# A change to a kernel

A Trainium2 kernel in raw Bass. Each change is traced through the code before it is run; then its result is given, and at the end why.

## The inputs

From the reference program:

~~~python
D_MODEL = 1024
BATCH = 1
SEQ = 256
DEPTH = 2
DEC_BATCH = 8
DEC_SEQ = 8
PAST_LEN = 1024
PAGE_SIZE = 128
N_EVEN = (DEPTH + 1) // 2
N_ODD = DEPTH // 2
D_A = D_MODEL // 2
DH_A = 64
H_A = D_A // DH_A
R_DECAY = 64
R_ICLR = 64
R_GATE = 128
A_PROJ = 3 * D_A + R_DECAY + R_ICLR + R_GATE
GN_EPS = 64e-5
D_B = D_MODEL // 2
H_B = 4
C_B = D_B // H_B
CHUNK = 128
D_C = D_MODEL // 2
H_C = 8
DH_C = D_C // H_C
CONV_W = 4
LRU_C = 8.0
D_D = D_MODEL // 2
H_D = 8
DH_D = D_D // H_D
DILATED = ((128, 1), (512, 4), (2048, 16))
WINDOW_MAX = 2048
ATT_BLOCK = 128
N_BUCKETS = 32
BUCKET_MAX_DIST = WINDOW_MAX
NEG_BIG = -1e30
N_GROUPS = 4
EXP_PER_GROUP = 4
N_EXPERTS = N_GROUPS * EXP_PER_GROUP
TOP_K_INNER = 2
D_EXPERT = 512
NORM_EPS = 1e-6
kernel_name = 'hybrid_rwkv7_gmlp_rglru_dilated_hmoe_step'
~~~

The reference program's inputs, by name, type and shape:

~~~text
x_prompt: float32 [1, 256, 1024]
x_sample: float32 [8, 8, 1024]
state_wkv: float32 [1, 8, 8, 64, 64]
state_shift: float32 [1, 8, 1792]
state_conv: float32 [1, 8, 3, 512]
state_rglru: float32 [1, 8, 512]
cache_k: float32 [1, 8, 1024, 8, 64]
cache_v: float32 [1, 8, 1024, 8, 64]
norm_mix: float32 [2, 1024]
norm_ffn: float32 [2, 1024]
norm_final: float32 [1024]
w_in_even: float32 [1, 1024, 2816]
w_out_even: float32 [1, 1024, 1024]
shift_mu: float32 [1, 1792]
decay_w0: float32 [1, 512]
decay_up: float32 [1, 64, 512]
iclr_a0: float32 [1, 512]
iclr_up: float32 [1, 64, 512]
gate_up: float32 [1, 128, 512]
key_k: float32 [1, 512]
key_a: float32 [1, 512]
bonus_r_k: float32 [1, 8, 64]
lnx_g: float32 [1, 512]
lnx_b: float32 [1, 512]
sgu_norm_g: float32 [1, 512]
sgu_norm_b: float32 [1, 512]
sgu_w: float32 [1, 4, 128, 128]
sgu_b: float32 [1, 4, 128]
w_in_odd: float32 [1, 1024, 2560]
w_out_odd: float32 [1, 1024, 1024]
conv_w: float32 [1, 4, 512]
conv_b: float32 [1, 512]
rgate_w: float32 [1, 8, 64, 64]
rgate_b: float32 [1, 512]
igate_w: float32 [1, 8, 64, 64]
igate_b: float32 [1, 512]
lru_lambda: float32 [1, 512]
rel_bias: float32 [32, 8]
router_group_w: float32 [2, 1024, 4]
router_group_b: float32 [2, 4]
router_expert_w: float32 [2, 1024, 16]
router_expert_b: float32 [2, 16]
exp_w_gate: float32 [2, 16, 1024, 512]
exp_w_up: float32 [2, 16, 1024, 512]
exp_w_down: float32 [2, 16, 512, 1024]
~~~

## The kernel

This version passes the check below. Parts that the changes do not touch are left out, as marked.

~~~python
from contextlib import ExitStack
import concourse.bass as bass
from concourse import mybir
F32 = mybir.dt.float32
F32R = mybir.dt.float32r
ALU = mybir.AluOpType
ACT = mybir.ActivationFunctionType
AX = mybir.AxisListType.X
P = 128
D = 1024
KT = D // P
TP = 256
# ... lines 13 to 74 left out
def decoder_layers(nc, ins, outs, stop=None):
    with ExitStack() as ctx:
# ... lines 77 to 85 left out
        h_hi = sb("h_hi", [P, KT, T], F32R)
# ... lines 87 to 105 left out
        ps = ctx.enter_context(nc.psum_tensor("ps", [P, 8, 512], F32))
# ... lines 107 to 196 left out
        def tile_product(eng, bank, slot, m, x_hi, x_lo):
            hi, lo = (v(slot).rearrange("p (m k n) -> p m k n", m=2, k=KT) for v in (hi_slot, lo_slot))
            for k in range(KT):
                eng.matmul(ps[:, bank, 0:T], hi[:, m, k, :], x_hi[:, k, :], start=(k == 0), stop=False)
                eng.matmul(ps[:, bank, 0:T], hi[:, m, k, :], x_lo[:, k, :], start=False, stop=False)
                mm = eng.matmul(ps[:, bank, 0:T], lo[:, m, k, :], x_hi[:, k, :], start=False, stop=(k == KT - 1))
# ... lines 203 to 205 left out
        def norm_act(eng, i, split, ready=None, between=None):
# ... lines 207 to 216 left out
        def norm_split_hi(eng, i):
            for q in range(2):
                eng.wait_ge(S("norm_h"), KT * i + 4 * (q + 1))
                eng.activation(h_hi[:, 4 * q:4 * q + 4, :], h32[:, 4 * q:4 * q + 4, :], ACT.Copy).then_inc(S("norm_hi"), 1)
# ... lines 221 to 234 left out
        def norm_split_lo(eng, i):
            for q in range(2):
                eng.wait_ge(S("norm_hi"), 2 * i + q + 1)
                eng.tensor_tensor(h_lo[:, 4 * q:4 * q + 4, :], h32[:, 4 * q:4 * q + 4, :],
                                  h_hi[:, 4 * q:4 * q + 4, :], ALU.subtract).then_inc(S("norm_lo"), 1)
        def half_product(eng, bank, slot, m, x_hi, x_lo, k0, start, stop):
            hi, lo = (v(slot).rearrange("p (k n) -> p k n", k=4) for v in (hi_slot, lo_slot))
            cols = slice(P * m, P * m + P)
            for k in range(4):
                eng.matmul(ps[:, bank, 0:T], hi[:, k, cols], x_hi[:, k0 + k, :], start=(start and k == 0), stop=False)
                eng.matmul(ps[:, bank, 0:T], hi[:, k, cols], x_lo[:, k0 + k, :], start=False, stop=False)
                mm = eng.matmul(ps[:, bank, 0:T], lo[:, k, cols], x_hi[:, k0 + k, :], start=False, stop=(stop and k == 3))
            return mm
        def dense_products(eng, at):
            def chunk_ready(c, it):
                eng.wait_ge(S("w_lo_made"), c + 1 + (0 if it is None else EXPERT_CHUNKS * it))
            def gate(c, e, it=None):
                more = 0 if it is None else HT * it
                for half in range(2):
                    chunk_ready(c + half, it)
                    for m in range(HT):
                        if e and half == 0:
                            eng.wait_ge(S("silu_made"), HT * (e - 1) + m + 1 + more)
                        mm = half_product(eng, m, (c - at + half) % 2, m, h_hi, h_lo, 4 * half, half == 0, half == 1)
                        mm.then_inc(S("tile_done"), 1)
            def up(c, e, it=None):
                more = 0 if it is None else 2 * HT * it
                for half in range(2):
                    chunk_ready(c + half, it)
                    for m in range(HT):
                        if e % NE and half == 0:
                            eng.wait_ge(S("down_added"), 2 * HT * e - 3 + m + more)
                        mm = half_product(eng, 4 + m, (c - at + half) % 2, m, h_hi, h_lo, 4 * half, half == 0, half == 1)
# ... lines 268 to 375 left out
        def dense_split_hi(eng, at, c, it=None):
# ... lines 377 to 380 left out
        def dense_split_lo(eng, at, c, it=None):
# ... lines 382 to 531 left out
        x_hi, x_lo = (v[:, :, :].rearrange("p a b -> p (a b)")[:, 0:2 * D].rearrange("p (r k n) -> p r k n", r=2, k=KT) for v in (h_hi, h_lo))
# ... lines 533 to 539 left out
        def sorted_pe(eng, layer, at):
            e0 = NE * layer
            def product(c, q, bank, between=None):
                xh, xl = x_hi[:, q % 2], x_lo[:, q % 2]
                for n in range(2):
# ... lines 545 to 547 left out
                    out = ps[:, bank, :]
# ... lines 549 to 731 left out
        def project_pe(eng, n, at, chunks, free=None):
            for i in range(2 * chunks):
# ... lines 734 to 738 left out
                mm = tile_product(eng, i % 8, W_SLOT[c], i % 2, h_hi, h_lo)
# ... lines 740 to 759 left out
        def mix0_act(eng):
# ... lines 761 to 802 left out
            eng.activation(h_hi[:, 4:8, :], gu, ACT.Copy).then_inc(S("y_hi"), 1)
# ... lines 804 to 819 left out
            eng.activation(h_hi[:, 0:4, :], s1, ACT.Copy).then_inc(S("y_hi"), 1)
        def mix0_dve(eng):
# ... lines 822 to 873 left out
            eng.tensor_tensor(h_lo[:, 4:8, :], gu, h_hi[:, 4:8, :], ALU.subtract).then_inc(S("y_lo"), 1)
# ... lines 875 to 916 left out
            eng.tensor_tensor(h_lo[:, 0:4, :], s1, h_hi[:, 0:4, :], ALU.subtract).then_inc(S("y_lo"), 1)
# ... lines 918 to 923 left out
            eng.wait_ge(S("in0_taken"), 2 * IN0_CHUNKS)
            eng.wait_ge(S("lora_in"), 2)
            for j in range(HT):
                eng.matmul(ps[:, j, 0:T], lora[0:64, 0, P * j:P * j + P], xs[0:64, 12, :], start=True, stop=True).then_inc(S("lora_done"), 1)
            for j in range(HT):
                eng.matmul(ps[:, 4 + j, 0:T], lora[64:128, 0, P * j:P * j + P], xs[64:128, 12, :], start=True, stop=True).then_inc(S("lora_done"), 1)
            eng.wait_ge(S("decay_sig"), HT)
            for j in range(HT):
                mm = eng.matmul(ps[:, 0, 0:T], ones, gv[:, j, :], start=(j == 0), stop=(j == HT - 1))
            mm.then_inc(S("sgu_sums"), 1)
            eng.wait_ge(S("mix0_vector"), MIX0_VECTOR["sgu_sq"])
            for j in range(HT):
                mm = eng.matmul(ps[:, 1, 0:T], ones, sq_gv[:, j, :], start=(j == 0), stop=(j == HT - 1))
            mm.then_inc(S("sgu_sums"), 1)
            eng.wait_ge(S("vn_made"), 1)
            eng.wait_ge(S("iclr_made"), HT)
            for i, (a, b) in enumerate(((0, 128), (128, 256), (256, 320))):
                for j in range(HT):
                    mm = eng.transpose(ps[0:b - a, 2 + i, P * j:P * j + P], gv[:, j, a:b], ident)
                mm.then_inc(S("vn_turned"), 1)
            eng.wait_ge(S("mix0_vector"), MIX0_VECTOR["sgu_masked"])
            eng.wait_ge(S("vn_tok_made"), 3)
            for j in range(HT):
                for i in range(2):
                    eng.matmul(ps[:, 4 + j, P * i:P * i + P], vn_tok[:, i, P * j:P * j + P], sw[:, j, :], start=True, stop=True)
                eng.matmul(ps[:, 4 + j, TP:T], vn_tok[0:TS, 2, P * j:P * j + P], sw8[:, j, :], start=True, stop=True).then_inc(S("gated_sums"), 1)
            eng.wait_ge(S("mix0_vector"), MIX0_VECTOR["kk_sq"])
            for j in range(HT):
                eng.matmul(ps[:, j, 0:T], head_ones, s5[:, j, :], start=True, stop=True).then_inc(S("head_sums"), 1)
            eng.wait_ge(S("mix0_vector"), MIX0_VECTOR["bonus_in"])
            for j in range(HT):
                eng.matmul(ps[:, j, 0:T], head_ones, s5[:, j, :], start=True, stop=True).then_inc(S("head_sums"), 1)
            eng.wait_ge(S("mix0_vector"), MIX0_VECTOR["wkv_operands"])
            eng.wait_ge(S("mix0_vector"), MIX0_VECTOR["bonus_made"])
            eng.wait_ge(S("y_lo"), 1)
            for g in range(3):
                wkv_group_pe(eng, g)
            eng.wait_ge(S("y_made"), 5)
            eng.wait_ge(S("sample_state"), HT)
            for j in range(HT):
                eng.matmul(ps[:, j, 0:T], head_ones, s1[:, j, :], start=True, stop=True).then_inc(S("head_sums"), 1)
            eng.wait_ge(S("mix0_vector"), MIX0_VECTOR["gn_sq"])
            for j in range(HT):
                eng.matmul(ps[:, 4 + j, 0:T], head_ones, s5[:, j, :], start=True, stop=True).then_inc(S("head_sums"), 1)
            for j in range(HT):
                eng.matmul(ps[:, j, 0:T], lora[:, 1, P * j:P * j + P], xs[:, 13, :], start=True, stop=True).then_inc(S("gate_up"), 1)
            eng.wait_ge(S("y_lo"), 2)
        def heads():
            return [(h, 64 * (h % 2), h // 2, (h % 2) * HT + h // 2) for h in range(8)]
        def pairs_of_heads():
            return [heads()[2 * j:2 * j + 2] for j in range(HT)]
        def parts(g):
            return [(2 * g, 0), (2 * g + 1, 64)] if g < 2 else [(4, 0)]
        def half(bank, par, n=64):
            return ps[:, bank + par, 0:HT * n].rearrange("p (j t) -> p j t", j=HT)
        def wkv_group_pe(eng, g):
            rows = P if g < 2 else 64
            def each(fn):
                for h, ho, j, s in heads():
                    for c, o in parts(g):
                        mm = fn(h, ho, j, s, c, o)
                return mm
            def small(bank, lhs, rhs):
                return each(lambda h, ho, j, s, c, o: eng.matmul(
                    half(bank, h % 2)[o:o + 64, j, :], lhs[o:o + 64, s, :], rhs[o:o + 64, s, :], start=True, stop=True))
            if g:
                eng.wait_ge(S("y_made"), 2 * g)
                eng.wait_ge(S("state_made"), 2 * g + 1)
            each(lambda h, ho, j, s, c, o: eng.matmul(
                half(0, h % 2, 128)[o:o + 64, j, :], s4[ho:ho + 64, j, C * c:C * c + C],
                ar[ho:ho + 64, j, c, :, :].rearrange("p w t -> p (w t)"), start=True, stop=True)).then_inc(S("gram"), 1)
            each(lambda h, ho, j, s, c, o: eng.matmul(
                half(4, h % 2)[o:o + 64, j, :], ar[ho:ho + 64, j, c, 0, :], s4[ho:ho + 64, j, C * c:C * c + C],
                start=True, stop=True)).then_inc(S("gram"), 1)
            each(lambda h, ho, j, s, c, o: eng.matmul(
                half(2, h % 2, 128)[o:o + 64, j, :], K_T[ho:ho + 64, j, C * c:C * c + C],
                ar[ho:ho + 64, j, c, :, :].rearrange("p w t -> p (w t)"), start=True, stop=True)).then_inc(S("gram"), 1)
            a, b = C * parts(g)[0][0], C * parts(g)[0][0] + rows
            for bank, v in ((6, V_T), (7, s4)):
                for j in range(HT):
                    mm = eng.transpose(ps[0:rows, bank, P * j:P * j + P], v[:, j, a:b], ident)
                mm.then_inc(S("turned"), 1)
            n = 3 if g < 2 else 0
            def filler():
                for _ in range(6):
                    eng.matmul(ps[:, 3, 256:512], h_hi[:, 0, 0:P], h_hi[:, 0, 0:256], start=True, stop=True)
            eng.wait_ge(S("diag_made"), g + 1)
            eng.wait_ge(S("gram_kept"), 4 * g + 2)
            small(0, ee, dd).then_inc(S("solve"), 1)
            small(4, dd, ee).then_inc(S("solve"), 1)
            eng.wait_ge(S("gram_kept"), 4 * g + 4)
            for j in range(HT):
                mm = eng.transpose(ps[0:rows, 2, P * j:P * j + P], K_T[:, j, a:b], ident)
            mm.then_inc(S("turned"), 1)
            filler()
            eng.wait_ge(S("tok_kept"), 3 * g + 2)
            base = SOLVES[g]
            eng.wait_ge(S("solve_kept"), base + 1)
            small(0, qq, d2).then_inc(S("solve"), 1)
            small(6, e2, d2).then_inc(S("solve"), 1)
            small(4, d2, qq).then_inc(S("solve"), 1)
            filler()
            eng.wait_ge(S("solve_kept"), base + 2)
            small(0, qq, d2).then_inc(S("solve"), 1)
            small(4, d2, qq).then_inc(S("solve"), 1)
            filler()
            for i, low in enumerate((lo16, lo32, lo64)[:n]):
                eng.wait_ge(S("solve_kept"), base + 3 + 2 * i)
                small(6, low, pp).then_inc(S("solve"), 1)
                filler()
                eng.wait_ge(S("solve_kept"), base + 4 + 2 * i)
                small(0, qq, d2).then_inc(S("solve"), 1)
                if i < 2:
                    small(4, d2, qq).then_inc(S("solve"), 1)
                filler()
            eng.wait_ge(S("solve_kept"), base + 3 + 2 * n)
            eng.wait_ge(S("tok_kept"), 3 * g + 3)
            each(lambda h, ho, j, s, c, o: eng.matmul(
                half(6, h % 2)[o:o + 64, j, :], gk_m[o:o + 64, s, 0:64], v_tok[o:o + 64, h, :], start=True, stop=True)).then_inc(S("akv"), 1)
            eng.wait_ge(S("akv_kept"), g + 1)
            for c, o in parts(g):
                if g < 2:
                    eng.wait_ge(S("state_made"), c + 1)
                    for h, ho, j, s in heads():
                        mm = eng.matmul(half(0, h % 2)[o:o + 64, j, :], ar[ho:ho + 64, j, c, 0, :], state[ho:ho + 64, j, :], start=True, stop=True)
                    mm.then_inc(S("a_s"), 1)
# ... lines 1050 to 1055 stand in the diff
                            for ho in (0, 64):
                                mm = eng.matmul(ps[ho:ho + 64, ho // 64, P * j:P * j + P].rearrange("p (w t) -> p w t", w=2)[:, :, NS * b:NS * b + NS],
                                                swkv[ho:ho + 64, j, b, :], ar[ho:ho + 64, j, c, :, NS * b:NS * b + NS], start=True, stop=True)
                    mm.then_inc(S("sample_s"), 1)
                    eng.wait_ge(S("sample_as_kept"), 1)
# ... lines 1061 to 1070 stand in the diff
                        eng.wait_ge(S("y_made"), c)
                    for pair in pairs_of_heads():
                        for h, ho, j, s in pair:
                            eng.matmul(ps[ho:ho + 64, 2, 64 * j:64 * j + 64], e2[o:o + 64, s, :], gb_m[o:o + 64, s, 64:128], start=True, stop=False)
                        for h, ho, j, s in pair:
                            mm = eng.matmul(ps[ho:ho + 64, 2, 64 * j:64 * j + 64], v_tok[o:o + 64, h, :], gk_m[o:o + 64, s, 64:128],
                                            start=False, stop=True)
                    mm.then_inc(S("y_rest"), 1)
                if g < 2:
                    for pair in pairs_of_heads():
                        for h, ho, j, s in pair:
                            eng.matmul(ps[ho:ho + 64, 3, 64 * j:64 * j + 64], b_tok[o:o + 64, h, :], e2[o:o + 64, s, :], start=True, stop=False)
                        for h, ho, j, s in pair:
                            mm = eng.matmul(ps[ho:ho + 64, 3, 64 * j:64 * j + 64], k_tok[o:o + 64, h, :], v_tok[o:o + 64, h, :],
# ... lines 1085 to 1090 stand in the diff
                        pair = pairs_of_heads()[j]
                        eng.wait_ge(S("qe_made"), 2 * j + 2)
                        eng.wait_ge(S("ve_made"), 2 * j + 2)
                        for h, ho, j, s in pair:
                            eng.matmul(ps[ho:ho + 64, SAMPLE_BANKS[j], :], b_tok[0:64, h, :], qe[h % 4], start=True, stop=False)
                        for h, ho, j, s in pair:
                            mm = eng.matmul(ps[ho:ho + 64, SAMPLE_BANKS[j], :], k_tok[0:64, h, :], ve[h % 4], start=False, stop=True)
                        mm.then_inc(S("sample_add"), 1)
        SOLVES = (0, 9, 18)
        SAMPLE_BANKS = (4, 5, 6, 7)
        d2_full = take(G0 + 2048 + 512 * 4, HT, TS)
        def wkv_group_act(eng, g):
            rows = P if g < 2 else 64
            for i, (bank, to) in enumerate(((6, v_tok), (7, b_tok), (2, k_tok))):
                eng.wait_ge(S("turned"), 3 * g + i + 1)
                eng.activation(to[0:rows, :, :].rearrange("p h v -> p (h v)"), ps[0:rows, bank, :], ACT.Copy).then_inc(S("tok_kept"), 1)
        def wkv_group_dve(eng, g):
            rows = P if g < 2 else 64
            n = 3 if g < 2 else 0
            base = SOLVES[g]
            mask = const("mask_prompt" if g < 2 else "mask_sample", rows)
            over = lambda m, k: m.unsqueeze(1).broadcast_to((rows, HT, k))
            done0 = sum(per_group(i) for i in range(g))
            def kept(ins_):
                ins_.then_inc(S("solve_kept"), 1)
            def wait_solve(k):
                eng.wait_ge(S("solve"), done0 + k)
            sl = lambda v: v[0:rows, :, :]
            q4 = lambda v, par: v[0:rows, HT * par:HT * par + HT, :]
            eng.wait_ge(S("gram"), 3 * g + 1)
            for par in range(2):
                eng.tensor_tensor(q4(gb_m, par), half(0, par, 128)[0:rows], over(mask, 128), ALU.mult).then_inc(S("gram_kept"), 1)
            eng.wait_ge(S("gram_kept"), 4 * g + 2)
            d8 = const("diag8", rows).unsqueeze(1).broadcast_to((rows, 8, 64))
            eye = const("eye64", rows).unsqueeze(1).broadcast_to((rows, 8, 64))
            next_reads(eng, eng.tensor_tensor(sl(dd), gb_m[0:rows, :, 0:64], d8, ALU.mult))
            eng.wait_ge(S("gram"), 3 * g + 2)
            for par in range(2):
                eng.tensor_tensor(q4(ee, par), half(4, par)[0:rows], over(const("low8", rows), 64), ALU.mult)
                for low, name in ((lo16, "low16"), (lo32, "low32"), (lo64, "low64"))[:n]:
                    eng.tensor_tensor(q4(low, par), half(4, par)[0:rows], over(const(name, rows), 64), ALU.mult)
            eng.tensor_tensor(sl(pp), sl(dd), eye, ALU.add).then_inc(S("diag_made"), 1)
            eng.wait_ge(S("gram"), 3 * g + 3)
            for par in range(2):
                eng.tensor_tensor(q4(gk_m, par), half(2, par, 128)[0:rows], over(mask, 128), ALU.mult).then_inc(S("gram_kept"), 1)
            eng.wait_ge(S("gram_kept"), 4 * g + 4)
            next_reads(eng, eng.tensor_tensor(sl(qq), sl(ee), eye, ALU.add))
            def take2(to, bank, add=None):
                for par in range(2):
                    if add is None:
                        last = eng.tensor_copy(q4(to, par), half(bank, par)[0:rows])
                    else:
                        last = eng.tensor_tensor(q4(to, par), q4(to, par), half(bank, par)[0:rows], ALU.add)
                return last
            wait_solve(1)
            take2(d2, 0)
            wait_solve(2)
            kept(take2(e2, 4))
            wait_solve(5)
            take2(pp, 0, True)
            take2(d2, 6)
            kept(take2(qq, 4, True))
            eng.wait_ge(S("solve_kept"), base + 2)
            wait_solve(7)
            take2(pp, 0, True)
            kept(take2(qq, 4, True))
            at = 7
            for i in range(n):
                eng.wait_ge(S("solve_kept"), base + 3 + 2 * i)
                wait_solve(at + 1)
                kept(take2(d2, 6))
                wait_solve(at + 2 + (i < 2))
                last = take2(pp, 0, True)
                if i < 2:
                    last = take2(qq, 4, True)
                kept(last)
                at += 2 + (i < 2)
            eng.wait_ge(S("akv"), g + 1)
            take2(dd, 6).then_inc(S("akv_kept"), 1)
            eng.wait_ge(S("akv_kept"), g + 1)
# ... lines 1171 to 1285 left out
        def mix1_act(eng):
# ... lines 1287 to 1324 left out
            eng.activation(h_hi[:, 0:4, :], gy, ACT.Copy).then_inc(S("y_hi"), 1)
# ... lines 1326 to 1361 left out
            eng.activation(h_hi[:, 4:8, :], q1, ACT.Copy).then_inc(S("y_hi"), 1)
        def mix1_dve(eng):
# ... lines 1364 to 1438 left out
            eng.tensor_tensor(h_lo[:, 0:4, :], gy, h_hi[:, 0:4, :], ALU.subtract).then_inc(S("y_lo"), 1)
# ... lines 1440 to 1513 left out
            eng.tensor_tensor(h_lo[:, 4:8, :], q1, h_hi[:, 4:8, :], ALU.subtract).then_inc(S("y_lo"), 1)
# ... lines 1515 to 1852 left out
~~~

## The check

Each version is built for the chip and then run in the instruction-level simulator with its race detector on. The run must end, and the outputs must be finite and agree with the reference within bounds. A version can fail by a data race, a semaphore race, a deadlock, NaN or inf, wrong values, a read of memory that it has not written, or a refusal by the build. The simulator fills memory that was never written with NaN and refuses most reads of bytes that still belong to an earlier tile.

## Change 1, to the kernel above

~~~diff
--- before.py
+++ after.py
@@ -1050,6 +1050,7 @@
                     for h, ho, j, s in heads():
                         mm = eng.matmul(half(4, h % 2)[ho:ho + 64, j, :], state[ho:ho + 64, j, :], ar[ho:ho + 64, j, c, 1, :], start=True, stop=True)
                     mm.then_inc(S("r_s"), 1)
+                    filler()
                 else:
                     for j in range(HT):
                         for b in range(NB):
@@ -1061,10 +1062,12 @@
                     for j in range(HT):
                         mm = eng.transpose(ps[0:TS, 2, P * j:P * j + P], d2_full[:, j, :], ident)
                     mm.then_inc(S("a_s"), 1)
+                    filler()
                 eng.wait_ge(S("rhs_made"), c + 1)
                 for h, ho, j, s in heads():
                     mm = eng.matmul(ps[o:o + 64, 6, 64 * s:64 * s + 64], pp[o:o + 64, s, :], ee[o:o + 64, s, :], start=True, stop=True)
                 mm.then_inc(S("q_done"), 1)
+                filler()
                 eng.wait_ge(S("q_kept"), c + 1)
                 def rest():
                     if c % 2:
@@ -1085,6 +1088,7 @@
                                             start=False, stop=True)
                     mm.then_inc(S("state_add"), 1)
                     rest()
+                    filler()
                 else:
                     rest()
                     for j in range(HT):
~~~

### Trace

1. Hunks in order.
 - Hunk 1: `filler()` after the `r_s` increment, prompt chunks only (g = 0, 1; c = 0 to 3).
 - Hunk 2a: `filler()` after the sample branch's `a_s` increment (g = 2, c = 4).
 - Hunk 2b: `filler()` after `q_done`, before `wait_ge(S("q_kept"), c + 1)`, for c = 0 to 4.
 - Hunk 3: `filler()` after `state_add` and `rest()`, for c = 0 to 3.
 - Each call issues six matmuls reading `h_hi[:, 0, 0:P]` and `h_hi[:, 0, 0:256]` and writing `ps[:, 3, 256:512]`, all 128 partitions. No semaphore is touched.

2. Are the operands legal? `filler` is defined in the same `wkv_group_pe`, before the chunk loop. h_hi is F32R in SBUF, stationary 128 columns, moving 256. The output is 256 fp32 columns, 1 KiB at byte 1024 of bank 3, which ends at byte 2048. The same call already runs earlier in each group. Legal.

3. Could h_hi k = 0 be rewritten meanwhile? The printed mix0 writers are `h_hi[:, 4:8, :]` from gu, which does not overlap, and `h_hi[:, 0:4, :]` from s1. The latter's source is also read by the head_sums matmuls issued after all groups, following `y_made` 5. The waits around the second copy are left out. The last new filler (c = 4) precedes `q_kept` 5, and the sample y depends on what follows it. No suspicion rests on a printed line here.

4. Who else uses bank 3? `half(2, h % 2, 128)` with par 1 is bank 3, columns 0:512, for the third gram. DVE reads it into gk_m and increments gram_kept to 4g+4. The `state_add` products write `ps[ho:ho + 64, 3, 64 * j:64 * j + 64]`, columns 0:256 over both partition halves. SAMPLE_BANKS are 4 to 7.

5. Hunk 1, c = 0: PE has passed `gram_kept` 4, so gk_m is out of bank 3, and no state_add exists yet. For c = 1, PE passed `wait_ge(S("state_made"), 2)` before a_s and r_s. That state includes the addition of chunk 0, so the bank-3 sum has been consumed. c = 3 waits for state_made 4 likewise. DVE may then be reading a_s in banks 0 and 1, or r_s in banks 4 and 5; bank 3 is not among them. Closed by the state_made wait.

6. Hunk 2a, g = 2: PE waited at entry for `y_made` 4 and `state_made` 5, so chunk 3's addition is consumed, then for gram_kept 12. Readers of the transposes use bank 2 and sample_s uses banks 0 and 1. Nothing printed touches bank 3.

7. Hunk 2b: q_done writes bank 6. Its reader uses bank 6 while the filler is in bank 3. The state_add of the current chunk is not yet issued, and the previous one was covered by state_made c+1. Clean.

8. Does a filler's start=True spoil an accumulation? It clears the written-bits of bank 3 in all four quadrants. Hunks 1 and 2b come before the next group's first start=True matmul; hunk 3 comes after its stop=True. No open group loses its bits.

9. Hunk 3, c = 0: `mm.then_inc(S("state_add"), 1)` makes state_add 1 and releases its consumer, which must read bank 3 columns 0:256 to form state. PE then runs `rest()`: at c = 0 the `if c % 2` wait is absent, it writes only bank 2, increments y_rest, and goes straight to six writes of bank 3. Is there a wait for the consumer between? None. The next `state_made` wait, value 2, stands at c = 1 after the filler.

10. c = 1: rest() waits for `y_made` 1, which concerns chunk 0; state_made 3 is first awaited at the g = 1 entry, after the filler. c = 2 repeats c = 0, and c = 3 awaits y_made 3, with state_made 5 awaited only in g = 2. Thus none of the four calls is ordered after the read of the same chunk's sum.

11. Do disjoint columns save it? Filler columns are 256:512 and the sum's are 0:256, so no value is overwritten. Under PSUM bank collisions, the Trainium skill says a TensorE write and another engine's access to one bank and quadrant collide even at different columns, and asks for guarding by bank and quadrant. Both accesses cover the same quadrants. The 16 small matmuls of rest() give elapsed time, not an order. The consuming instruction is in the left-out lines; only its need for bank 3 follows from the state_add signal.

12. Ranking: hunks 1, 2a and 2b close on state_made and gram_kept. Hunk 3 leaves PE writing bank 3 unordered with the reader of state_add, first at g = 0, c = 0. Numbers would stay right and no wait can stall. The forecast is a race by PSUM bank conflict, with the remaining doubt being how the hidden reader is timed and checked.

Verdict before the run: it fails with a data race (chance of passing: 25 in 100).

### Result

The version failed with a data race.

~~~text
PsumBankConflict: PSUM bank conflict (core 0): PE WRITE(ps) and the earlier DVE READ(ps) both use PSUM bank 3, partitions 0-31, and nothing orders them: the earlier instruction is DVE instruction #182 and engine PE is only synchronized with DVE instructions through #181.
Prior Instruction I-2473 : DVE TensorTensor wait:S[state_add]>=1 out=[dt.float32@state_set:[[256, 128], [1, 256]]] in=[dt.float32@state_set:[[256, 128], [1, 256]], dt.float32@ps_set+1536:[[4096, 128], [1, 256]]] op=AluOpType.add  update:S[vector_step]++1
Current Instruction I-5417 :  PE Matmult out=[dt.float32@ps_set+1792:[[4096, 128], [1, 256]]] in=[dt.float32r@h_hi_set:[[2560, 128], [1, 256]], dt.float32r@h_hi_set:[[2560, 128], [1, 128]]] start_tensor_calc=True stop_tensor_calc=True tile_size=(128, 128) tile_position=(0, 0) 
~~~

## Trying a fix

Steps 9 to 11 found this: I-5417 is the filler after `rest()`, writing bank 3 at +1792; I-2473, awaiting `state_add` 1, reads +1536. Bank 7 suits that call: `akv_kept` g + 1 released it and prompt chunks never use it, whereas waiting for `state_made` would lose the overlap.

~~~diff
--- before.py
+++ after.py
@@ -1005,7 +1005,7 @@
                 mm.then_inc(S("turned"), 1)
             n = 3 if g < 2 else 0
-            def filler():
+            def filler(bank=3):
                 for _ in range(6):
-                    eng.matmul(ps[:, 3, 256:512], h_hi[:, 0, 0:P], h_hi[:, 0, 0:256], start=True, stop=True)
+                    eng.matmul(ps[:, bank, 256:512], h_hi[:, 0, 0:P], h_hi[:, 0, 0:256], start=True, stop=True)
             eng.wait_ge(S("diag_made"), g + 1)
             eng.wait_ge(S("gram_kept"), 4 * g + 2)
@@ -1089,5 +1089,5 @@
                     mm.then_inc(S("state_add"), 1)
                     rest()
-                    filler()
+                    filler(7)
                 else:
                     rest()
~~~

Bank 7 last held the akv product, whose second DVE copy carries `akv_kept`, awaited before the chunks. The products of the prompt chunks use banks 0 to 6 only. The next bank-7 transposes follow in PE order and signal `turned` afterwards. Fillers left in bank 3 stand behind `state_made` or `gram_kept`. No open accumulation is in bank 7, and no wait is added. Left-out accesses, including the h_hi writers, are the remaining risk. Chance of passing: 90 in 100.

The patched version passed the check.

The run confirms that `filler(7)` removes the conflict and that the three added fillers left in bank 3 pass beside it; the patched version was not run on a chip. It cures the fault: no wait is added, all four added calls stay, and the call after `rest()` can still overlap the reader of `state_add`. That no left-out line of another engine accesses bank 7 unordered with this filler is not printed; it rests on the check, which found no such conflict. No other printed place needs mending.

## Why change 1 failed

The rule that decides the case stands in the message and in the Trainium skill's PSUM page: two engines may not be in one bank and quadrant unordered, whichever columns they use.

Before the change, the fillers in bank 3 came before the group's first `state_add` and were covered by `gram_kept` 4g+4 and, for g > 0, by `state_made` 2g+1 at entry.

On a chip the run can go wrong when the two overlap: the skill page gives a collision error and wrong data for the reader. Whether the 16 matmuls of `rest()` would hide it is not run.

The trace in hindsight. Steps 9 to 11 decided it, and they hold. One sentence goes too far: step 12's "Numbers would stay right" follows from the disjoint columns only while the two accesses do not overlap in time, since a colliding reader can get wrong data.

Step 9's claim that the consumer reads bank 3, columns 0:256, rested on a left-out instruction; the message confirms it. Step 5's "the bank-3 sum has been consumed" also rests on left-out producers of `state_made`, as do step 3 on h_hi and step 7 on the bank-6 reader. The patched version keeps the fillers of hunks 1, 2a and 2b in bank 3 and passes, so the check finds those orders in place.

The result settles the doubt whether the hidden reader is checked against the filler. Step 10's three later calls were not seen to conflict in bank 3, since the check stopped at the first and the patched version moves all four to bank 7.

To carry over. When dummy matmuls are added to keep PE busy, check their PSUM bank against every access of another engine, read or write, that no wait orders with them, by bank and quadrant rather than by column. Look first at the readers that the increments before them release and that PE has not yet waited for.
